# A change to a kernel

A Trainium2 kernel in raw Bass. Each change is traced through the code before it is run; then its result is given, and at the end why.

## The inputs

From the reference program:

~~~python
D_MODEL = 2048
BATCH = 1
SEQ = 512
DEPTH = 2
DEC_BATCH = 1
DEC_SEQ = 64
PAST_LEN = 256
CHUNK = 64
D_MIX = D_MODEL
HEAD_DIM = 128
D_LRU = D_MIX // 2
LRU_BLOCKS = 8
LRU_BLOCK = D_LRU // LRU_BLOCKS
CONV_W = 4
LRU_C = 8.0
D_BAND = D_MIX // 4
N_BAND_HEADS = D_BAND // HEAD_DIM
BAND_PAST_CHUNKS = 8
BAND_PAST = BAND_PAST_CHUNKS * CHUNK
REL_CLIP = 256
D_DSA = D_MIX - D_LRU - D_BAND
N_DSA_HEADS = D_DSA // HEAD_DIM
N_IDX_HEADS = 16
IDX_DIM = 64
TOPK_MAX = 256
Q_BLOCK = 128
ROPE_THETA = 500000.0
ROPE_FRAC = 4
EPS = 1e-6
NEG = -1e30
SPLITS = (D_LRU, D_LRU, D_BAND, D_BAND, D_BAND, D_BAND, D_DSA, D_DSA, D_DSA, D_DSA,
          N_IDX_HEADS * IDX_DIM, IDX_DIM, N_IDX_HEADS)
D_IN = sum(SPLITS)
kernel_name = 'hybrid_streaming_encoder_step'
_drawn_inputs = setup_inputs
def setup_inputs(seed: int = 0) -> dict:
    key = jax.random.key(seed)
    ks = jax.random.split(key, 32)
    f32 = jnp.float32
    def nrm(k, shape, s):
        return jax.random.normal(k, shape, f32) * s
    band_rows = min(BAND_PAST, PAST_LEN)
    return {
        'x_prompt': nrm(ks[0], (BATCH, SEQ, D_MODEL), 1.0),
        'x_sample': nrm(ks[1], (DEC_BATCH, DEC_SEQ, D_MODEL), 1.0),
        'c_prompt': nrm(ks[2], (BATCH, D_MODEL), 1.0),
        'c_sample': nrm(ks[3], (DEC_BATCH, D_MODEL), 1.0),
        'state_conv': nrm(ks[4], (DEPTH, DEC_BATCH, CONV_W - 1, D_LRU), 1.0),
        'state_lru': nrm(ks[5], (DEPTH, DEC_BATCH, D_LRU), 0.5),
        'cache_band_k': nrm(ks[6], (DEPTH, DEC_BATCH, band_rows, N_BAND_HEADS, HEAD_DIM), 1.0),
        'cache_band_v': nrm(ks[7], (DEPTH, DEC_BATCH, band_rows, N_BAND_HEADS, HEAD_DIM), 1.0),
        'cache_dsa_k': nrm(ks[8], (DEPTH, DEC_BATCH, PAST_LEN, N_DSA_HEADS, HEAD_DIM), 1.0),
        'cache_dsa_v': nrm(ks[9], (DEPTH, DEC_BATCH, PAST_LEN, N_DSA_HEADS, HEAD_DIM), 1.0),
        'cache_dsa_idx_k': nrm(ks[10], (DEPTH, DEC_BATCH, PAST_LEN, IDX_DIM), 1.0),
        'g_norm': 1.0 + nrm(ks[11], (DEPTH, D_MODEL), 0.02),
        'w_ada': nrm(ks[12], (DEPTH, D_MODEL, 3 * D_MODEL), 0.5 * D_MODEL ** -0.5),
        'b_ada': nrm(ks[13], (DEPTH, 3 * D_MODEL), 0.02),
        'w_in': nrm(ks[14], (DEPTH, D_MODEL, D_IN), D_MODEL ** -0.5),
        'conv_w': nrm(ks[15], (DEPTH, CONV_W, D_LRU), CONV_W ** -0.5),
        'conv_b': nrm(ks[16], (DEPTH, D_LRU), 0.02),
        'w_rg': nrm(ks[17], (DEPTH, LRU_BLOCKS, LRU_BLOCK, LRU_BLOCK), LRU_BLOCK ** -0.5),
        'b_rg': nrm(ks[18], (DEPTH, D_LRU), 0.02),
        'w_ig': nrm(ks[19], (DEPTH, LRU_BLOCKS, LRU_BLOCK, LRU_BLOCK), LRU_BLOCK ** -0.5),
        'b_ig': nrm(ks[20], (DEPTH, D_LRU), 0.02),
        'lru_lambda': jax.random.uniform(ks[21], (DEPTH, D_LRU), f32, 4.3, 9.0),
        'rel_bias': nrm(ks[22], (DEPTH, N_BAND_HEADS, 2 * REL_CLIP + 1), 0.5),
        'g_branch': 1.0 + nrm(ks[23], (DEPTH, D_MIX), 0.02),
        'w_out': nrm(ks[24], (DEPTH, D_MIX, D_MODEL), D_MIX ** -0.5),
        'g_final': 1.0 + nrm(ks[25], (D_MODEL,), 0.02),
    }
def setup_inputs(seed=0):
    import zlib
    import numpy as np
    out = dict(_drawn_inputs(seed))
    spreads = {}
    factors = {'b_rg': 8.0, 'b_ig': 7.882, 'g_branch': 6.601, 'g_final': 2.725}
    for name, (base, spread) in spreads.items():
        noise = np.random.default_rng([zlib.crc32(name.encode()), seed]).standard_normal(out[name].shape)
        drawn = base * np.exp(spread * noise) if base else spread * noise
        out[name] = __import__('jax').numpy.asarray(drawn.astype(out[name].dtype))
    for name, factor in factors.items():
        out[name] = (out[name] * factor).astype(out[name].dtype)
    return out
~~~

## The kernel

This version passes the check below. Parts that the changes do not touch are left out, as marked.

~~~python
from contextlib import ExitStack
import concourse.bass as bass
import numpy as np
from concourse import mybir
F32 = mybir.dt.float32
F32R = mybir.dt.float32r
BF16 = mybir.dt.bfloat16
ALU = mybir.AluOpType
ACT = mybir.ActivationFunctionType
AX = mybir.AxisListType
P = 128
D_MODEL, SEQ, DEC, PAST, DEPTH = 2048, 512, 64, 256, 2
# ... lines 13 to 16 left out
G = D_LRU // P
# ... lines 18 to 41 left out
KEYS = NEW_K + DEC
NS = PAST + DEC
W = SEQ + 3 + DEC + 1
S0 = SEQ + 3
WH = W // 2
# ... lines 47 to 54 left out
def build(nc, inp, out, scratch):
    with ExitStack() as ctx:
# ... lines 57 to 73 left out
        lbf = sb("lb", [P, 3 * 584])
        rope = sb("rope", [P, 2, T])
        ki_t = sb("ki_t", [P, KEYS])
# ... lines 77 to 98 left out
        sp_ = sb("sp", [P, 6, G])
# ... lines 100 to 111 left out
        q_t = [cut(T) for _ in range(2)]
        k_t = [cut(KEYS) for _ in range(2)]
        s_sb = [cut(512) for _ in range(2)]
# ... lines 115 to 118 left out
        cv = cut(2 * P).rearrange("p (b n) -> p b n", b=2)
        bias = cut(512)
        first = at
        p_t = [cut(512) for _ in range(2)]
        v_tok = cut(5 * P).rearrange("p (b n) -> p b n", b=5)
        k_tok = cut(5 * P).rearrange("p (b n) -> p b n", b=5)
        lb = [work[:, first + n * 584:first + (n + 1) * 584] for n in range(2)] \
            + [lbf[:, n * 584:(n + 1) * 584] for n in range(3)] \
            + [work[:, first + 2 * 584:first + 3 * 584]]
        vrow = acc[:, 0:2 * P].rearrange("p (a n) -> p a n", a=2)
        d_rot = lb[3]
        ada_w = work[:, :].rearrange("p (s k n) -> p s k n", s=4, k=KC)
        ada_row = [sqb[0:2, n, 0:AB] for n in (1, 2)]
        raw_flat = raw[:, :, :, :].rearrange("p c k n -> p (c k n)")
        XC = D_MODEL // 2
        x_row = [raw_flat[:, 0:XC], raw_flat[:, XC:2 * XC], lbf[:, 640:640 + XC],
# ... lines 135 to 140 stand in the diff
        x_old = [lb[n][:, 0:T] for n in (2, 3, 4)] + [qi_raw[:, :]]
        proj = [ctx.enter_context(nc.psum_tensor(f"proj{b}", [P, 2, 512], F32)) for b in range(2)]
        misc = ctx.enter_context(nc.psum_tensor("misc", [P, 4, 512], F32))
        s_ps = [misc[:, 0, :], misc[:, 1, :]]
        t_ps = misc[:, 2, :]
        o_ps = misc[:, 3, :]
        idx_ps = s_ps + [o_ps, t_ps]
        c_in = sem("c_in")
        const_in = sem("const_in")
        x_in = [sem(f"x_in{s}") for s in range(5)]
        xt_made = sem("xt_made")
        xt_read = sem("xt_read")
        x_kept = sem("x_kept")
        x_whole = sem("x_whole")
        c_row_made = sem("c_row_made")
        c_ready = sem("c_ready")
# ... lines 157 to 185 left out
        idx_made = sem("idx_made", 1)
# ... lines 187 to 202 left out
        hs_ready = sem("hs_ready", 1)
        sq_made = sem("sq_made")
        sq_used = sem("sq_used", 1)
        bias_in = sem("bias_in")
        ck_in = sem("ck_in")
        cv_in = sem("cv_in")
        ki_out = sem("ki_out", 16)
        tok_out = sem("tok_out", 16)
        stat_ready = sem("stat_ready")
        stat_out = sem("stat_out", 16)
        old_in = [sem(f"old_in{s}") for s in range(4)]
        rel_rows = sem("rel_rows")
        rel_out = sem("rel_out")
        lam_exp = sem("lam_exp")
        x_new = sem("x_new", 1)
        g_in = sem("g_in")
        yt_made = sem("yt_made")
        yt_read = sem("yt_read")
        y_out = [sem(f"y_out{s}") for s in range(2)]
# ... lines 222 to 228 stand in the diff
            return 3 + 8 * h + e + (0 if h < 5 else min(e + 1, 4) if h == 5 else 4)
        def tile_made(eng, l, t):
            hold(eng, chunks_used, chunk_no(l, t, 4))
        block = ctx.enter_context(nc.Block())
        def wide(ps, n=HALF):
            return ps[:, :, 0:n]
        def halves(ap):
            return ap.rearrange("p (a n) -> p a n", a=2)
        def q_cols(b):
            return slice(b * P, b * P + NQ[b])
        def key_cols(b):
            return slice(0, NK[b]) if b < 4 else slice(SEQ, KEYS)
        PARTS = ((0, SEQ, 0), (SEQ, T, 1))
        T_EV = 3 + 8 * 8 + 4
        SQ_U = 33
# ... lines 244 to 246 left out
        def _(sp):
            for s, n in started:
                sp.sem_inc(s, n)
            for dst, src in (
                (ident[:, :], inp["ident"]),
                (vrow[0:16, 0, :], inp["c_prompt"].rearrange("a (r p) -> (a r) p", p=P)),
                (vrow[16:32, 0, :], inp["c_sample"].rearrange("a (r p) -> (a r) p", p=P)),
            ):
                sp.dma_start(dst, src).then_inc(c_in, 16)
            for i in range(10):
                b, slot, cols = i // 2, i % 5, slice(i % 2 * XC, (i % 2 + 1) * XC)
                if i >= 5:
                    sp.wait_ge(xt_read, 2 * (i - 4))
                src = inp["x_prompt"][0, b * P:(b + 1) * P, cols] if b < 4 else inp["x_sample"][0][:, cols]
                sp.dma_start(x_row[slot][0:src.shape[0], :], src).then_inc(x_in[slot], 16)
            for dst, src in (
                (ones[:, :], inp["ones"]), (swap_i[:, :], inp["swap_i"]), (swap_d[:, :], inp["swap_d"]),
# ... lines 264 to 270 stand in the diff
                    ("b_ada", V1["b_ada"], ADA), ("g_norm", V1["g_norm"], KT),
                    ("conv_w", V1["conv_w"], 4 * G), ("conv_b", V1["conv_b"], G),
                    ("b_rg", V1["b_rg"], G), ("b_ig", V1["b_ig"], G), ("lru_lambda", V1["lam"], G),
                    ("g_branch", V2["g_branch"], KT), ("state_lru", V2["state_lru"], G),
                    ("state_conv", V2["state_conv"], 3 * G),
                )):
                    src = inp[name][l]
                    src = {1: lambda a: a.rearrange("(r p) -> r p", p=P),
                           2: lambda a: a.rearrange("a (r p) -> (a r) p", p=P),
                           3: lambda a: a.rearrange("a b (r p) -> (a b r) p", p=P)}[len(src.shape)](src)
                    sp.dma_start(vrow[row:row + rows, int(n > 6), :], src).then_inc(vec_in, 16)
                hold(sp, o_made, l * 40)
                hold(sp, tok_out, l * TOK)
                w_ada = inp["w_ada"][l].rearrange("(k p) n -> p k n", p=P)
                def load_ada(s, col):
                    sp.dma_start(ada_w[:, s], w_ada[:, s * KC:(s + 1) * KC, bass.ds(col, AB)])\
                        .then_inc(ada_in[s], 16)
                for s in range(4):
                    load_ada(s, 0)
                with sp.Fori(1, ADA_BLOCKS) as j:
                    for s in range(4):
                        hold(sp, ada_used, (l * ADA_BLOCKS + j) * 4 + (s - 3))
                        load_ada(s, j * AB)
                sp.dma_start(rope[:, :, :], inp["rope_i"]).then_inc(rope_in, 16)
                sp.dma_start(ci[:, :, :], inp["cache_dsa_idx_k"][l, 0].rearrange("(b p) n -> p b n", p=P))\
                    .then_inc(ci_in, 16)
                w_in = inp["w_in"][l].rearrange("(k p) n -> p k n", p=P)
                w_out = inp["w_out"][l].rearrange("(k p) n -> p k n", p=P)
                def load(w, t, col, width=P, cs=range(4)):
                    for c in cs:
                        hold(sp, lo_ready, chunk_no(l, t, c) + 1 - RING)
                        sp.dma_start(raw[:, c, :, 0:width],
                                     w[:, c * KC:(c + 1) * KC, bass.ds(col, width)]).then_inc(raw_in[c], 16)
# ... lines 304 to 310 stand in the diff
                    sp.dma_start(w_rg[:, :], inp["w_rg"][l, g]).then_inc(gate_w_in, 16)
                    sp.dma_start(w_ig[:, :], inp["w_ig"][l, g]).then_inc(gate_w_in, 16)
                def load_head_extras(h, values):
                    kind = "band" if h < HEADS else "dsa"
                    if values:
                        hold(sp, o_made, (l * 8 + h) * 5)
                    else:
                        hold(sp, y_neg, (l * 8 + h) * 5)
                        if h < HEADS:
                            sp.dma_start(bias, scratch["windows"][l * HEADS + h]).then_inc(bias_in, 16)
                    src = inp[f"cache_{kind}_{'v' if values else 'k'}"][l, 0, :, h % HEADS, :]
                    sp.dma_start(cv if values else ck, src.rearrange("(b p) n -> p b n", p=P))\
                        .then_inc(cv_in if values else ck_in, 16)
                for h in range(8):
                    load(w_in, HEAD + 4 * h, head_col(h, 0))
                    if h > 0:
# ... lines 327 to 344 left out
                with sp.Fori(1, 4) as jj:
# ... lines 346 to 349 left out
            hold(sp, o_made, DEPTH * 40)
# ... lines 351 to 358 left out
            hold(sp, tok_out, DEPTH * TOK)
            hold(sp, ki_out, DEPTH * 32)
            hold(sp, stat_out, DEPTH * 64)
            sp.wait_ge(x_kept, 64 + DEPTH * KT * 16)
        @block.gpsimd
        def _(pool):
            pool.wait_ge(c_ready, 1)
            pool.wait_ge(xt_read, 20)
            pool.tensor_tensor(sqx, xy[:, 0, :], xy[:, 0, :], ALU.mult)
            for k in range(1, KT):
                pool.tensor_tensor(sq[:, :], xy[:, k, :], xy[:, k, :], ALU.mult)
                pool.drain()
                pool.tensor_tensor(sqx, sqx, sq[:, :], ALU.add)
                pool.drain()
            pool.drain().then_inc(x_whole, 1)
            def lower(l, base, k0=0, k1=KT):
                for k in range(k0, k1):
                    if k % 2 == 0:
                        pool.wait_ge(h_split, l * 2 * KT + base + k + 1)
                        pool.tensor_tensor(act_lo[:, k, :], xy[:, k, :], act_hi[:, k, :].bitcast(F32),
                                           ALU.subtract).then_inc(h_low_g, 1)
            def split(l, t, width=P, cs=range(4)):
                for c in cs:
                    pool.wait_ge(hi_ready, chunk_no(l, t, c) + 1)
# ... lines 383 to 389 stand in the diff
                    split(l, t)
                lower(l, KT, 0, G + HEADS)
                split(l, OUT + 1, cs=(0, 1, 2))
                lower(l, KT, G + HEADS, KT)
                split(l, OUT + 1, cs=(3,))
                with pool.Fori(OUT + 2, TILES) as t:
                    split(l, t)
        @block.tensor
        def _(pe):
            pe.wait_ge(c_in, 48)
            pe.transpose(proj[0][:, 0, 0:32], vrow[0:32, 0, :], ident[0:32, 0:32]).then_inc(vec_made, 1)
            for b in range(5):
                n = P if b < 4 else DEC
                for k4 in range(4):
                    e = 4 * b + k4
                    slot = e // 2 % 5
                    pe.wait_ge(x_in[slot], 16 * (e // 10 + 1))
                    if e >= 4:
                        pe.wait_ge(xt_read, e - 3)
                    for k in range(4):
                        c = (e % 2 * 4 + k) * P
                        m = pe.transpose(misc[:, e % 4, k * P:k * P + n], x_row[slot][0:n, c:c + P],
                                         ident[0:n, 0:n])
                    m.then_inc(xt_made, 1)
            def sum_squares(ps, src):
                for half in range(2):
                    m = pe.matmul(ps[:, half, 0:HALF], ones[:, :], src[:, half * HALF:(half + 1) * HALF],
                                  start=True, stop=True)
# ... lines 418 to 424 stand in the diff
                        hold(pe, ada_in[s], (l * ADA_BLOCKS + j + 1) * 16)
                        for kk in range(KC):
                            k = s * KC + kk
                            m = pe.matmul(s_ps[n][0:2, :], sc[:, k, :], ada_w[:, s, kk, :],
                                          start=(k == 0), stop=(k == KT - 1))
                        m.then_inc(ada_used, 1)
                def turn_modulation(j, n):
                    hold(pe, ada_read, l * ADA_BLOCKS + j + 1)
                    for i in range(AB // P):
                        m = pe.matmul(t_ps[:, bass.ds(j * 8 + 2 * i, 2)], ada_row[n][:, i * P:(i + 1) * P],
                                      ident[0:2, 0:2], start=True, stop=True)
                    m.then_inc(ada_turned, 1)
                modulate(0, 0)
                hold(pe, vec_in, (l + 1) * 160)
                pe.transpose(t_ps[:, 0:P], vrow[:, 0, :], ident[:, :])
                pe.transpose(o_ps[:, 0:48], vrow[0:48, 1, :], ident[0:48, 0:48]).then_inc(vec_made, 1)
# ... lines 441 to 446 left out
                with pe.Fori(0, 2) as i:
# ... lines 448 to 451 left out
                with pe.Fori(2, GATE // 2) as i:
# ... lines 453 to 459 left out
                def chunks(t, b, use, cs, width=P, acts=None):
                    for c in cs:
# ... lines 462 to 467 left out
                        for kk in range(KC):
                            k = c * KC + kk
                            for half in range(2):
                                cols = slice(half * HALF, (half + 1) * HALF)
                                dst = proj[b][0:width, half, 0:HALF]
# ... lines 473 to 476 left out
                            for half in range(2):
                                cols = slice(half * HALF, (half + 1) * HALF)
                                m = pe.matmul(proj[b][0:width, half, 0:HALF], w_lo[:, c, kk, 0:width],
                                              act_hi[:, k, cols], start=False, stop=(k == KT - 1))
                        m.then_inc(chunks_used, 1)
                def swap(t_evac, b, perm, src, n, keys=False):
# ... lines 483 to 485 left out
                    for half, at_, a, z in parts:
                        m = pe.matmul(proj[b][0:n, half, at_:at_ + z - a], perm, src[0:n, a:z],
# ... lines 488 to 491 left out
                def scores(q, first=False):
                    hold(pe, roped, l * 17 + q + 2)
                    for e, (b, hh) in enumerate((b, hh) for b in (1, 2, 3, 4) for hh in range(2)):
                        hold(pe, idx_read, l * 64 + (8 * q + e - 3 if not first or e > 3 else 0))
                        rows = slice(64 * hh, 64 * hh + 64)
                        pe.matmul(idx_ps[e % 4][0:NQ[b], 0:NK[b]], qi_rot[rows, q_cols(b)],
                                  ki_t[rows, key_cols(b)], start=True, stop=True).then_inc(idx_made, 1)
# ... lines 499 to 514 left out
                def query_tile(q, b, use, first=False):
                    chunks(QI + q, b, use, (0, 1))
                    swap(QI - 1 + q, 1 - b, swap_i[:, :], qi_raw, P)
                    chunks(QI + q, b, use, (2, 3))
                    if first:
                        hold(pe, ki_ready, l + 1)
                        hold(pe, t_read, l * T_EV + 2)
                    scores(q - 1, first)
                query_tile(1, 0, 1, True)
                with pe.Fori(0, 3) as it:
                    query_tile(2 * it + 2, 1, it + 1)
                    query_tile(2 * it + 3, 0, it + 2)
                def gates(g):
                    hold(pe, gates_read, l * G + g)
                    hold(pe, conv_ready, l * G + g + 1)
                    hold(pe, gate_w_in, (l * G + g + 1) * 32)
# ... lines 531 to 537 stand in the diff
                    if not first:
                        gates(g - 1)
                    chunks(LRU + 2 * g, 1, g + 4, (1,))
                    if first:
                        swap(QI + 7, 0, swap_i[:, :], qi_raw, P)
                    chunks(LRU + 2 * g, 1, g + 4, (2, 3))
                    if first:
                        scores(7)
                        hold(pe, idx_read, (l + 1) * 64)
# ... lines 547 to 553 stand in the diff
                    def score(b):
                        if b < 2:
                            hold(pe, s_read, l * 40 + 5 * h)
                        else:
                            hold(pe, s_read, l * 40 + 5 * h + b - 1)
                        pe.matmul(s_ps[b % 2][0:NQ[b], 0:NK[b]], q[:, q_cols(b)], k[:, key_cols(b)],
                                  start=True, stop=True).then_inc(s_made, 1)
                    def turn(b, e):
                        t_event(t_no(h, e))
                        hold(pe, p_ready, l * 40 + 5 * h + b + 1)
                        for j in range(0, NK[b], P):
                            n = min(P, NK[b] - j)
                            m = pe.transpose(t_ps[0:n, j:j + NQ[b]], s_sb[b % 2][0:NQ[b], j:j + n],
                                             ident[0:NQ[b], 0:NQ[b]])
                        m.then_inc(t_made, 1)
                    def mix(b, e):
# ... lines 570 to 625 left out
                for h in range(9):
                    for s in range(8):
# ... lines 628 to 632 left out
                        if h == 6 and s < 4:
                            hold(pe, sq_used, l * SQ_U + G + HEADS)
# ... lines 635 to 652 left out
                for half in range(2):
                    hold(pe, sq_used, l * SQ_U + KT + half)
                    pe.matmul(misc[:, half, 0:HALF], ones[:, :], sqb[:, 2, half * HALF:(half + 1) * HALF],
                              start=True, stop=True).then_inc(ss_made, 1)
                    if half == 0:
# ... lines 658 to 662 left out
                with pe.Fori(1, KT // 2) as jj:
                    out_tile(2 * jj, 1, jj + OUT // 2)
                    out_tile(2 * jj + 1, 0, jj + OUT // 2 + 1)
            hold(pe, x_new, DEPTH * KT)
            for b in range(5):
# ... lines 668 to 676 left out
                if b == 0:
                    pe.wait_ge(x_whole, DEPTH + 1)
                    hold(pe, bank_free[0], DEPTH * USES[0])
# ... lines 680 to 684 left out
        def _(act):
            act.wait_ge(c_row_made, 1)
            act.activation(sq[:, 0:32], vec0[:, 0:32], ACT.Tanh, scale=0.5).then_inc(c_row_made, 1)
            def square(u, src, ready, value):
                hold(act, ready, value)
                hold(act, sq_used, u)
                act.activation(sq[:, :], src, ACT.Square).then_inc(sq_made, 1)
            act.wait_ge(rel_rows, 1)
            act.wait_ge(ada_used, 8)
            act.dma_start(scratch["rows"], lbf[0:8, 0:640]).then_inc(rel_out, 16)
            act.wait_ge(rel_out, 16)
            act.dma_start(scratch["windows"], bass.AP(scratch["rows"].tensor, 0, [[640, 8], [1, P], [1, 512]]))\
                .then_inc(rel_out, 16)
            act.wait_ge(rel_out, 32)
            act.dma_start(scratch["windows"][:, 0:CHUNK, 0:CHUNK], inp["blocked"]).then_inc(rel_out, 16)
            act.wait_ge(xt_read, 20)
            for c in range(4):
                act.wait_ge(ada_used, 8 + 4 * c)
# ... lines 703 to 709 stand in the diff
                act.activation(sp_[:, 0, :], sp_[:, 0, :], ACT.Exp, scale=-1.0)
                act.drain().then_inc(lam_exp, 1)
                def root(r, n):
                    hold(act, ms_ready, l * 3 + n + 1)
                    act.activation(r, r, ACT.Sqrt).then_inc(r_ready, 1)
                def upper(t, cs, width=P, more=0):
                    for c in cs:
                        hold(act, raw_in[c], (l * TILES + t + 1) * 16)
                        hold(act, chunks_used, chunk_no(l, t, c) + 1 - RING + more)
                        act.activation(w_hi[:, c, :, 0:width], raw[:, c, :, 0:width], ACT.Copy)\
                            .then_inc(hi_ready, 1)
                root(r_x, 0)
                for k in range(KT):
                    hold(act, norm_x, l * 2 * KT + k + 1)
                    act.activation(act_hi[:, k, :], xy[:, k, :], ACT.Copy).then_inc(h_split, 1)
                def take(t, b, pairs, free):
# ... lines 726 to 741 left out
                t_take(0, [(ki_t[64 * n:64 * n + 64, SEQ:NEW_K], t_ps[0:64, 0:2 * P]) for n in range(2)])
                upper(QI + 1, (2, 3))
                hold(act, roped, l * 17 + 1)
                for n in range(2):
                    act.activation(ki_t[64 * n:64 * n + 64, 0:SEQ], qi_raw[0:64, 0:SEQ], ACT.Copy)
                    act.activation(ki_t[64 * n:64 * n + 64, NEW_K:KEYS], qi_raw[0:64, SEQ:T], ACT.Copy)
# ... lines 748 to 759 left out
                def relus(q, first=False):
                    for e, (b, hh) in enumerate((b, hh) for b in (1, 2, 3, 4) for hh in range(2)):
                        hold(act, idx_made, l * 64 + 8 * q + e + 1)
# ... lines 763 to 768 left out
                    relus(q - 1, first)
                query_tile(1, 0, True)
                with act.Fori(0, 3) as it:
                    query_tile(2 * it + 2, 1)
                    query_tile(2 * it + 3, 0)
                def take_input(g):
                    tile_made(act, l, LRU + 2 * g)
                    hold(act, conv_ready, l * G + g)
                    hold(act, pad_ready, l + 1)
                    take(LRU, 1, [(lb[0][:, 3:3 + HALF], proj[1][:, 0, 0:HALF]),
                                  (lb[0][:, 3 + HALF:3 + SEQ], proj[1][:, 1, 0:SEQ - HALF]),
                                  (lb[0][:, S0 + 3:S0 + 3 + DEC], proj[1][:, 1, SEQ - HALF:HALF])], True)
                def take_gate_path(t, b, n):
                    tile_made(act, l, t)
                    hold(act, zs_ready, l * 16 + n)
                    act.activation(halves(z_t[:, :]), wide(proj[b]), ACT.Tanh, scale=0.5)
                    act.drain().then_inc(evac, 1)
                def gates(g):
                    hold(act, gates_made, l * G + g + 1)
                    hold(act, hs_ready, l * G + g)
                    for n in range(2):
                        act.activation(lb[2 + n][:, 0:W].rearrange("p (a n) -> p a n", a=2),
                                       misc[:, 2 * n:2 * n + 2, 0:WH], ACT.Tanh, scale=0.5,
                                       bias=hb[:, n, bass.ds(g, 1)])
                    act.drain().then_inc(gates_read, 1)
                    act.activation(lb[4][:, 0:W], lb[2][:, 0:W], ACT.Tanh,
                                   scale=sp_[:, 4, bass.ds(g, 1)], bias=sp_[:, 4, bass.ds(g, 1)])
                    act.activation(lb[5][:, 0:W], lb[2][:, 0:W], ACT.Exp,
                                   scale=sp_[:, 5, bass.ds(g, 1)], bias=sp_[:, 5, bass.ds(g, 1)])
                    act.drain()
                    act.activation(lb[2][:, 0:W], lb[4][:, 0:W], ACT.Sqrt)
                    act.drain().then_inc(root_made, 1)
                def square_states(g):
                    hold(act, hs_ready, l * G + g + 1)
                    hold(act, sq_used, l * SQ_U + g)
                    act.activation(sq[:, 0:SEQ], lb[4][:, 0:SEQ], ACT.Square)
                    act.activation(sq[:, SEQ:T], lb[4][:, S0:S0 + DEC], ACT.Square)
                    act.drain().then_inc(sq_made, 1)
                def recurrent_block(g, first=False):
                    upper(LRU + 1 + 2 * g, (0, 1))
                    if not first:
                        gates(g - 1)
                    upper(LRU + 1 + 2 * g, (2, 3))
                    take_input(g)
                    if first:
                        relus(7)
                    upper(LRU + 2 + 2 * g, (0, 1))
                    if not first:
                        square_states(g - 1)
# ... lines 818 to 824 stand in the diff
                    kind = "band" if h < HEADS else "dsa"
                    def exp(b):
                        hold(act, y_neg, l * 40 + 5 * h + b + 1)
                        x = s_sb[b % 2][0:NQ[b], 0:NK[b]]
                        act.activation(x, x, ACT.Exp, scale=-1.0, bias=nmx[0:NQ[b], b % 2:b % 2 + 1],
                                       accum_out=rsum[0:NQ[b], b % 2:b % 2 + 1])
                        act.drain().then_inc(exp_made, 1)
                    def take_turned(b, e):
                        hold(act, o_made, l * 40 + 5 * h + max(b - 1, 0))
                        if b < 4:
                            t_take(t_no(h, e), [(p_t[b % 2][:, 0:NK[b]], t_ps[:, 0:NK[b]])])
                        else:
                            t_take(t_no(h, e), [
                                (p_t[0][:, 0:2 * P].rearrange("p (b n) -> p b n", b=2)[:, :, 0:DEC],
                                 t_ps[:, 0:2 * P].rearrange("p (b n) -> p b n", b=2)[:, :, 0:DEC]),
                                (p_t[0][0:DEC, 2 * P:2 * P + DEC], t_ps[0:DEC, 2 * P:2 * P + DEC])])
# ... lines 841 to 870 left out
                    elif s == 7:
                        take_turned(4, 7)
                        hold(act, o_read_v, l * 16 + 2 * h + 1)
                        hold(act, sq_used, l * SQ_U + G + h)
# ... lines 875 to 937 left out
                def root_third(half):
                    hold(act, ss_made, l * 3 + 2 + half)
                    act.activation(r_b[2][:, half * HALF:(half + 1) * HALF], misc[:, half, 0:HALF], ACT.Sqrt,
# ... lines 941 to 946 left out
                def out_tile(j, last=False, first=False):
                    if not last and not first:
                        upper(OUT + 1 + j, range(4))
                    square(l * SQ_U + KT + 1 + j, xy[:, j, :] if isinstance(j, int)
                           else xy[:, bass.ds(j, 1), :].rearrange("p a n -> p (a n)"),
                           x_new, l * KT + j + 1)
                    act.dma_start(scratch["x_keep"][l + 1, :, j], xy[:, j, :] if isinstance(j, int)
# ... lines 954 to 956 left out
                with act.Fori(1, KT - 1) as j:
                    out_tile(j)
                out_tile(KT - 1, True)
            act.wait_ge(ms_ready, DEPTH * 3 + 1)
# ... lines 961 to 964 left out
        def _(dve):
# ... lines 966 to 986 left out
                    dve.tensor_copy(xy[:, 4 * k4:4 * k4 + 4, b * P:b * P + n],
                                    misc[:, e % 4, :].rearrange("p (k n) -> p k n", k=4)[:, :, 0:n])\
                        .then_inc(xt_read, 1)
            dve.wait_ge(const_in, CONSTS * 16)
            for n in range(2):
                dve.tensor_scalar(lbf[0:8, 384 + n * P:384 + (n + 1) * P], ones[0:8, :], lbf[0:8, 383:384],
                                  None, ALU.mult)
            dve.drain().then_inc(rel_rows, 1)
            def add_squares(dst, u, a=0, z=T):
                hold(dve, sq_made, u + 1)
                tt(dst[:, a:z], dst[:, a:z], sq[:, a:z], ALU.add)
                dve.drain().then_inc(sq_used, 1)
            def mean_square(ps, dst, n, value):
                hold(dve, ss_made, value)
                dve.tensor_scalar(halves(dst), wide(ps), 1.0 / n, EPS, ALU.mult, ALU.add)
# ... lines 1002 to 1008 stand in the diff
                dve.drain().then_inc(vec_ready, 1)
                dve.tensor_scalar(hg[:, :], vec2[:, 0:KT], 0.5, None, ALU.mult)
                dve.tensor_scalar(hb[:, :, :], vec1[:, V1["b_rg"]:V1["lam"]]
                                  .rearrange("p (a g) -> p a g", a=2), 0.5, None, ALU.mult)
                def read_modulation(j, n):
                    hold(dve, ada_used, (l * ADA_BLOCKS + j + 1) * 4)
                    hold(dve, ada_turned, l * ADA_BLOCKS + j - 1)
                    dve.tensor_copy(ada_row[n], s_ps[n][0:2, :]).then_inc(ada_read, 1)
                with dve.Fori(0, 2) as i:
                    for n in range(2):
                        read_modulation(2 * i + n, n)
                e_, z_, z2, p_, m_ = (sp_[:, n, :] for n in range(5))
                hold(dve, lam_exp, l + 1)
                dve.tensor_scalar(z_, e_, 2.0, None, ALU.add)
                dve.tensor_scalar(m_, vec1[:, V1["lam"]:], -1.0, 0.0, ALU.mult, ALU.max)
# ... lines 1024 to 1080 left out
                dve.memset(lb[0][:, 0:3], 0.0)
                dve.memset(lb[0][:, S0 + 3 + DEC:W + 4], 0.0)
                dve.memset(lb[0][:, S0:S0 + 3], 0.0)
# ... lines 1084 to 1098 left out
                def query(q, b, first=False):
                    if not first:
                        hold(dve, idx_made, l * 64 + 8 * q)
# ... lines 1102 to 1116 left out
                with dve.Fori(0, 3) as it:
# ... lines 1118 to 1126 left out
                    dve.memset(acc[0:CHUNK, end - CHUNK:end], NEG)
                dve.drain()
                def best(blocks, rows):
                    for n, b in enumerate(blocks):
                        dve.max(top8[0:rows, n, :], acc[0:rows, ACC[b]:ACC[b] + NK[b]])
                    dve.drain()
                    for n, b in enumerate(blocks):
                        a = acc[0:rows, ACC[b]:ACC[b] + NK[b]]
                        dve.match_replace(a, top8[0:rows, n, :], a, TAKEN)
                    dve.drain()
                def col(v, base, g):
                    return v[:, bass.ds(base + g, 1)]
                def convolve(g):
                    state = vec2[:, V2["state_conv"]:V2["state_conv"] + 3 * G]\
                        .rearrange("p (j g) -> p j g", g=G)
                    dve.tensor_copy(lb[0][:, S0:S0 + 3], state[:, :, bass.ds(g, 1)]
# ... lines 1143 to 1149 stand in the diff
                                    x[:, S0 + DEC:S0 + DEC + 3])
                    dve.tensor_scalar(y, x[:, 0:W], col(vec1, V1["conv_w"], g), col(vec1, V1["conv_b"], g),
                                      ALU.mult, ALU.add)
                    for j in range(1, CONV_W):
                        dve.drain()
                        stt(y, x[:, j:j + W], col(vec1, V1["conv_w"] + j * G, g), y, ALU.mult, ALU.add)
                    dve.drain().then_inc(conv_ready, 1)
                def gate_path(t, b, dst):
                    hold(dve, evac, l * OUT + t + 1)
                    stt(halves(dst), halves(z_t[:, :]), 1.0, wide(proj[b]), ALU.add, ALU.mult)
                    dve.drain().then_inc(bank_free[b], 1)
                    dve.drain().then_inc(zs_ready, 1)
                def tile(v, j):
                    if isinstance(j, int):
                        return v[:, j, :]
# ... lines 1165 to 1171 stand in the diff
                    dve.drain()
                    dve.tensor_scalar(a, t, -1.0, 1.0, ALU.mult, ALU.add)
                    stt(s, s, 0.5, ti, ALU.mult, ALU.mult)
                    dve.drain()
                    dve.tensor_tensor_scan(t[:, 0:SEQ], a[:, 0:SEQ], s[:, 0:SEQ], 0.0, ALU.mult, ALU.add)
                    dve.tensor_tensor_scan(t[:, S0:S0 + DEC], a[:, S0:S0 + DEC], s[:, S0:S0 + DEC],
                                           col(vec2, V2["state_lru"], g), ALU.mult, ALU.add)
                    dve.drain().then_inc(hs_ready, 1)
                    dve.tensor_copy(stat[:, 3, bass.ds(g, 1)], t[:, SEQ - 1:SEQ])
                    dve.tensor_copy(stat[:, 7, bass.ds(g, 1)], t[:, S0 + DEC - 1:S0 + DEC])
                    y = tile(xy, g)
                    for a_, z_, at_ in ((0, SEQ, 0), (SEQ, T, S0)):
                        stt(y[:, a_:z_], t[:, at_:at_ + z_ - a_], col(hg, 0, g), y[:, a_:z_],
# ... lines 1185 to 1198 stand in the diff
                        turned = t_no(h - 1, 7) if b < 2 else t_no(h, {2: 2, 3: 3, 4: 5}[b])
                        hold(dve, t_made, l * T_EV + turned + 1)
                        hold(dve, s_made, l * 40 + 5 * h + b + 1)
                        if h >= HEADS:
                            mask = selm[0:NQ[b], SEL[b]:SEL[b] + NK[b]]
                        elif b < 4:
                            mask = bias[:, 0:NK[b]][:, ::-1]
                        else:
                            mask = bias[0:DEC, CHUNK:CHUNK + NS][:, ::-1]
                        x = s_sb[b % 2][0:NQ[b], 0:NK[b]]
                        stt(x, s_ps[b % 2][0:NQ[b], 0:NK[b]], -SCALE, mask, ALU.mult, ALU.subtract)
                        dve.drain().then_inc(s_read, 1)
                        dve.tensor_reduce(nmx[0:NQ[b], b % 2:b % 2 + 1], x, AX.X, ALU.min)
                        dve.drain().then_inc(y_neg, 1)
                    def normalise(b):
                        hold(dve, exp_made, l * 40 + 5 * h + b + 1)
# ... lines 1215 to 1231 left out
                    elif s in (7, 8):
# ... lines 1233 to 1237 left out
                        if h == 7:
                            add_squares(sqb[:, 2, :], l * SQ_U + G + s, a, z)
                        elif s == 8:
                            add_squares(sqb[:, 1 + h // HEADS, :], l * SQ_U + G + h)
                def invert_rms(half):
                    hold(dve, r_ready, l * 5 + 4 + half)
                    r = r_b[2][:, half * HALF:(half + 1) * HALF]
# ... lines 1245 to 1252 left out
                for h in range(9):
                    for s in range(8):
# ... lines 1255 to 1258 left out
                        if h == 0 and s == 3:
                            for _ in range(TOPK_S // 8):
                                best((4,), DEC)
# ... lines 1262 to 1306 left out
                def out_tile(j, jj, s, first=False):
# ... lines 1308 to 1311 left out
                    for half, a, z, w in ((0, 0, HALF, 0), (1, HALF, SEQ, 0), (1, SEQ, T, 1)):
                        gate = mod[:, 2 * KT + j, w:w + 1] if isinstance(j, int) else \
                            mod[:, bass.ds(2 * KT + j, 1), w:w + 1].rearrange("p a n -> p (a n)")
                        stt(x[:, a:z], proj[b][:, half, a - half * HALF:z - half * HALF], gate,
# ... lines 1316 to 1318 left out
                    add_squares(sqx, l * SQ_U + KT + 1 + j)
                for s in range(4):
                    out_tile(s, 0, s, first=s == 0)
                with dve.Fori(1, 4) as jj:
# ... lines 1323 to 1325 left out
            dve.wait_ge(ss_made, DEPTH * 3 + 1)
# ... lines 1327 to 1334 left out
            dve.wait_ge(r_ready, DEPTH * 5 + 1)
# ... lines 1336 to 1348 left out
_OUTS = {
    "y_prompt": (1, SEQ, D_MODEL), "y_sample": (1, DEC, D_MODEL),
    "p_conv": (DEPTH, 1, CONV_W - 1, D_LRU), "p_lru": (DEPTH, 1, D_LRU),
    "p_band_k": (DEPTH, 1, SEQ, HEADS, HD), "p_band_v": (DEPTH, 1, SEQ, HEADS, HD),
    "p_dsa_k": (DEPTH, 1, SEQ, HEADS, HD), "p_dsa_v": (DEPTH, 1, SEQ, HEADS, HD),
    "p_dsa_idx_k": (DEPTH, 1, SEQ, IDX_DIM),
    "s_conv": (DEPTH, 1, CONV_W - 1, D_LRU), "s_lru": (DEPTH, 1, D_LRU),
    "s_band_k": (DEPTH, 1, DEC, HEADS, HD), "s_band_v": (DEPTH, 1, DEC, HEADS, HD),
    "s_dsa_k": (DEPTH, 1, DEC, HEADS, HD), "s_dsa_v": (DEPTH, 1, DEC, HEADS, HD),
    "s_dsa_idx_k": (DEPTH, 1, DEC, IDX_DIM),
}
def _rotary(rows, group, width):
    pos = np.concatenate([np.arange(SEQ), PAST + np.arange(DEC)]).astype(np.float32)
    half = width // 2
    inv = np.float32(ROPE_THETA) ** (-np.arange(half, dtype=np.float32) / np.float32(half))
# ... lines 1364 to 1366 left out
    for r in range(0, rows, group):
        table[r:r + half, 0] = table[r + half:r + width, 0] = np.cos(ang)
        table[r:r + half, 1] = -np.sin(ang)
        table[r + half:r + width, 1] = np.sin(ang)
# ... lines 1371 to 1384 left out
def kernel(**inputs):
# ... lines 1386 to 1397 left out
    scratch = {
        "rows": nc.dram_tensor("rel_rows", (8, 640), F32, kind="Internal").ap(),
        "windows": nc.dram_tensor("rel_windows", (8, P, 512), F32, kind="Internal").ap(),
        "x_keep": nc.dram_tensor("x_keep", (DEPTH + 1, P, KT, T), F32, kind="Internal").ap(),
# ... lines 1402 to 1405 left out
~~~

## The check

Each version is built for the chip and then run in the instruction-level simulator with its race detector on. The run must end, and the outputs must be finite and agree with the reference within bounds. A version can fail by a data race, a semaphore race, a deadlock, NaN or inf, wrong values, a read of memory that it has not written, or a refusal by the build. The simulator fills memory that was never written with NaN and refuses most reads of bytes that still belong to an earlier tile.

## Change 1, to the kernel above

~~~diff
--- before.py
+++ after.py
@@ -135,6 +135,7 @@
                  rope[:, :, :].rearrange("p a n -> p (a n)")[:, 0:XC], acc[:, 2 * P:2 * P + XC]]
         g_row = work[:, 0:D_MODEL]
         y_row = [work[:, 2048 + 2048 * j:4096 + 2048 * j] for j in range(2)]
+        conv_y = (lb[1], ki_t[:, 0:584])
         r_x = lb[2][:, 0:T]
         r_b = [lb[n][:, 0:T] for n in (2, 4, 3)]
         z_t = qi_raw
@@ -222,7 +223,8 @@
         ticks = sem("ticks")
         def hold(eng, s, value):
             eng.wait_ge(s, value + start[s.name])
-            eng.sem_inc(ticks, 1)
+            if not isinstance(value, int):
+                eng.sem_inc(ticks, 1)
         def chunk_no(l, t, c):
             return l * CHUNKS + t * 4 + c
         def t_no(h, e):
@@ -264,7 +266,7 @@
                 (lbf[0:8, 0:384], inp["rel_bias"].rearrange("l h n -> (l h) n")[:, REL - P + 1:]),
             ):
                 sp.dma_start(dst, src).then_inc(const_in, 16)
-            with sp.Fori(0, DEPTH) as l:
+            for l in range(DEPTH):
                 hold(sp, vec_made, l + 1)
                 hold(sp, norm_x, l * 2 * KT)
                 for n, (name, row, rows) in enumerate((
@@ -304,7 +306,7 @@
                 load(w_in, KI, COL_KI, 80)
                 with sp.Fori(0, 8) as q:
                     load(w_in, QI + q, COL_QI + q * P)
-                with sp.Fori(0, G) as g:
+                for g in range(G):
                     load(w_in, LRU + 2 * g, COL_XA + g * P)
                     load(w_in, LRU + 1 + 2 * g, COL_ZA + g * P)
                     hold(sp, gates_made, l * G + g)
@@ -383,7 +385,7 @@
                     pool.tensor_tensor(w_lo[:, c, :, 0:width], raw[:, c, :, 0:width],
                                        w_hi[:, c, :, 0:width].bitcast(F32), ALU.subtract)\
                         .then_inc(lo_ready, 1)
-            with pool.Fori(0, DEPTH) as l:
+            for l in range(DEPTH):
                 lower(l, 0)
                 split(l, KI, 80)
                 with pool.Fori(1, OUT + 1) as t:
@@ -418,7 +420,7 @@
                 m.then_inc(ss_made, 1)
             pe.wait_ge(xt_read, 20)
             pe.wait_ge(c_ready, 1)
-            with pe.Fori(0, DEPTH) as l:
+            for l in range(DEPTH):
                 def modulate(j, n):
                     hold(pe, ada_read, l * ADA_BLOCKS + j - 1)
                     for s in range(4):
@@ -531,7 +533,8 @@
                     for n, w in enumerate((w_rg, w_ig)):
                         for half in range(2):
                             m = pe.matmul(misc[:, 2 * n + half, 0:WH], w[:, :],
-                                          lb[1][:, half * WH:(half + 1) * WH], start=True, stop=True)
+                                          conv_y[g % 2][:, half * WH:(half + 1) * WH],
+                                          start=True, stop=True)
                     m.then_inc(gates_made, 1)
                 def recurrent_block(g, first=False):
                     chunks(LRU + 2 * g, 1, g + 4, (0,))
@@ -547,7 +550,7 @@
                         t_event(2)
                     chunks(LRU + 1 + 2 * g, 0, g + 5, range(4))
                 recurrent_block(0, True)
-                with pe.Fori(1, G) as g:
+                for g in range(1, G):
                     recurrent_block(g)
                 def head_side(h, s):
                     q, k = q_t[h % 2], k_t[h % 2]
@@ -703,7 +706,7 @@
                 act.dma_start(scratch["x_keep"][0][:, c * KC:(c + 1) * KC], xy[:, c * KC:(c + 1) * KC, :])\
                     .then_inc(x_kept, 16)
             act.wait_ge(rel_out, 48)
-            with act.Fori(0, DEPTH) as l:
+            for l in range(DEPTH):
                 hold(act, vec_ready, l + 1)
                 act.activation(sp_[:, 0, :], vec1[:, V1["lam"]:], ACT.Abs)
                 act.drain()
@@ -818,7 +821,7 @@
                     upper(LRU + 2 + 2 * g, (2, 3))
                     take_gate_path(LRU + 1 + 2 * g, 0, g)
                 recurrent_block(0, True)
-                with act.Fori(1, G) as g:
+                for g in range(1, G):
                     recurrent_block(g)
                 def head_side(h, s):
                     q, k = q_t[h % 2], k_t[h % 2]
@@ -1002,7 +1005,7 @@
                 dve.drain()
                 dve.reciprocal(dst, dst)
                 dve.drain().then_inc(ms_ready, 1)
-            with dve.Fori(0, DEPTH) as l:
+            for l in range(DEPTH):
                 hold(dve, vec_made, l + 2)
                 dve.tensor_copy(vec1[:, :], t_ps[:, 0:P])
                 dve.tensor_copy(vec2[:, :], o_ps[:, 0:48])
@@ -1143,7 +1146,7 @@
                                     .rearrange("p j a -> p (j a)"))
                     hold(dve, evac, l * OUT + LRU + 2 * g + 1)
                     dve.drain()
-                    x, y = lb[0], lb[1][:, 0:W]
+                    x, y = lb[0], conv_y[g % 2][:, 0:W]
                     dve.tensor_copy(stat[:, 0:3, bass.ds(g, 1)].rearrange("p j a -> p (j a)"),
                                     x[:, SEQ:SEQ + 3])
                     dve.tensor_copy(stat[:, 4:7, bass.ds(g, 1)].rearrange("p j a -> p (j a)"),
@@ -1165,7 +1168,8 @@
                     return v[:, bass.ds(j, 1), :].rearrange("p a n -> p (a n)")
                 def recur(g):
                     hold(dve, root_made, l * G + g + 1)
-                    x, s, ti, t, a = (lb[n][:, 0:W] for n in (1, 2, 3, 4, 5))
+                    x = conv_y[g % 2][:, 0:W]
+                    s, ti, t, a = (lb[n][:, 0:W] for n in (2, 3, 4, 5))
                     stt(s, a, 1.0, s, ALU.add, ALU.mult)
                     stt(t, a, 1.0, t, ALU.add, ALU.mult)
                     stt(ti, ti, 1.0, x, ALU.add, ALU.mult)
@@ -1185,14 +1189,16 @@
                             ALU.mult, ALU.mult)
                     add_squares(sqb[:, 0, :], l * SQ_U + g)
                 def recurrent_block(g, first=False):
+                    for _ in range(2):
+                        best((1, 2, 3), P)
+                    if g == 1:
+                        hold(dve, idx_made, (l + 1) * 64)
+                    convolve(g)
                     if not first:
                         recur(g - 1)
-                    convolve(g)
-                    for _ in range(2):
-                        best((1, 2, 3), P)
                     gate_path(LRU + 1 + 2 * g, 0, tile(xy, g))
                 recurrent_block(0, True)
-                with dve.Fori(1, G) as g:
+                for g in range(1, G):
                     recurrent_block(g)
                 def head_side(h, s):
                     def logits(b):
~~~

### Trace

1. The diff, hunk by hunk.
 - `conv_y = (lb[1], ki_t[:, 0:584])`: a second home for the convolution result, in the indexer key buffer.
 - `hold`: `ticks` is incremented only when the value is not an int.
 - sp, pool, pe, act and dve: `Fori(0, DEPTH)` becomes `range(DEPTH)`. Every `g` loop over recurrent blocks becomes `range` too.
 - PE `gates`: the moving operand is `conv_y[g % 2]` instead of `lb[1]`.
 - DVE `convolve`: `y` is `conv_y[g % 2][:, 0:W]`. `recur`: `x` comes from the same tuple.
 - DVE `recurrent_block`: order is now `best` twice, at g = 1 a hold on `idx_made`, `convolve(g)`, `recur(g-1)`, `gate_path`. Before, it was `recur(g-1)`, `convolve(g)`, `best`, `gate_path`.

2. Shapes of the new tuple. W = 512 + 3 + 64 + 1 = 580 and WH = 290, so PE reads columns 0:290 and 290:580 and DVE writes 0:580. `ki_t` is `[P, KEYS]`, and KEYS exceeds SEQ + DEC = 576 by the 256 past keys, since `ki_t[.., SEQ:NEW_K]` takes `t_ps[0:64, 0:2 * P]`. So KEYS = 832 and 584 columns fit. All operands start at partition 0, and no space is added.

3. Loops turned into Python. `tile` has a branch for int `j`; `bass.ds(g, 1)`, `inp[name][l]` and `scratch["windows"][l * HEADS + h]` all take ints. Arithmetic for wait values is unchanged. No printed line waits on `ticks`, so dropping some increments lifts no printed order. This closes for the printed lines.

4. Is `ki_t` free when `convolve(1)` writes it? Its readers are the index matmuls, `ki_t[rows, key_cols(b)]`, each `.then_inc(idx_made, 1)`. Eight queries of eight give 64 per layer, and DVE executes `hold(dve, idx_made, (l + 1) * 64)` before `convolve(1)`: 64 for l = 0, 128 for l = 1. `scores(7)` is in PE block 0, so the hold cannot depend on block 1. The ACT copies into `ki_t` precede those matmuls through the chain that let them run. Any other reader would be in the left-out lines.

5. Is `conv_y` overwritten too early? `convolve(2)` writes `lb[1]`, last read by PE `gates(0)` and DVE `recur(0)`. `recur(0)` runs in DVE block 1 after `root_made` reaches l*G + 1, and that comes from ACT `gates(0)`, which held `gates_made` at 1. So both reads are past. At g = 7, `ki_t` was last read for g = 5, and `recur(5)` ran in block 6. The double buffer itself holds.

6. Does the new order deadlock? At g = 3, DVE `convolve(3)` needs `evac` from ACT `take_input(3)`, which follows ACT `gates(2)`. That holds `hs_ready` at l*G + 2, from `recur(1)` in DVE block 2, already done, and `gates_made` 3, which needs `conv_ready` 3 from `convolve(2)`, also in block 2. Then `recur(2)` needs `root_made` 3, given by the same `gates(2)`. `square_states(2)` needs `hs_ready` 3, and `add_squares` needs its `sq_made`; both come before `take_gate_path(3)`. No cycle.

7. Which orders did the old sequence supply through `conv_ready`? Old: `convolve(g)` came after all of `recur(g-1)` on DVE, so `conv_ready` l*G + g + 1 covered every access of `recur(g-1)`. PE `gates(g)` holds that value, and ACT `gates(g)` holds PE's `gates_made`. Now `conv_ready` g + 1 fires before `recur(g-1)` starts. Question: does ACT `gates(g)` write anything that `recur(g-1)` still touches?

8. Take g = 2. ACT `gates(2)` holds `gates_made` 3 and `hs_ready` 2, the latter from `recur(1)`. It writes `lb[2]`, `lb[3]`, then `act.activation(lb[4][:, 0:W], lb[2][:, 0:W], ACT.Tanh, ...)`, then `lb[5]`. In `recur(1)`, `t` is `lb[4]`. The line `dve.drain().then_inc(hs_ready, 1)` stands after the scans but before
 `dve.tensor_copy(stat[:, 3, ...], t[:, SEQ - 1:SEQ])`, the copy at S0 + DEC - 1, and two `stt(y..., t[:, ...], ...)`. Those four read `lb[4]` after the increment. `lb[2]`, `lb[3]` and `lb[5]` are finished before it, so `hs_ready` covers them but not `lb[4]`.

9. Is there another edge from those four reads to ACT `gates(2)`, which sits in ACT block 3? DVE increments after the reads, in turn:
 - `sq_used` from `add_squares(.., l * SQ_U + 1)`: the next ACT wait needing it is `square_states(2)`, value l*SQ_U + 2, after `gates(2)` on ACT.
 - `bank_free[0]` and `zs_ready` from `gate_path` of block 2: ACT needs that `zs_ready`, l*16 + 3, in `take_gate_path` of block 3, after `gates(2)`. PE needs that bank for the bank-0 tile of block 3, which follows `gates(2)` on PE.
 - `conv_ready` 4 from `convolve(3)`: it needs `take_input(3)`, after `gates(2)` on ACT.
 Earlier ACT waits do not help: `take_gate_path` of block 2 holds `zs_ready` l*16 + 2, from DVE block 1; `square_states(1)` holds `hs_ready` 2, and `sq_used` only at l*SQ_U + 1, from `recur(0)`. `gates(2)` on PE holds `gates_read` 2, `conv_ready` 3 and `gate_w_in`; none follows `recur(1)`'s tail. The `upper` calls wait on `chunks_used`, and of the banks PE's chunks that they count need only bank 0 of DVE block 1 and bank 1, freed by ACT.

10. So the write of `lb[4]` by ACT `gates(g)` and the tail reads of `lb[4]` by DVE `recur(g-1)` have no ordering chain, from g = 1 on in printed blocks. The engines are independent processors, joined only by semaphores, as the Trainium skill's architecture page says. In time the tail is normally over long before, since a block of matmuls lies between, so values would likely stay right; the missing order remains.

11. Weighing. The shapes, the `ki_t` handover and the wait counts close. The swap of `convolve` and `recur` removes the one chain that protected `lb[4]` after `hs_ready`. A detector that requires order rather than luck should report ACT against DVE on `lb[4]` in layer 0, before any later effect. The residual doubt is the left-out lines and whether the detector sees an overlap that timing hides. The forecast is a data race.

Verdict before the run: it fails with a data race (chance of passing: 14 in 100).

### Result

The version failed with a data race.

~~~text
RaceCondition: Single-core race (core 0)
WRITE(lb) without proper synchronization with prior op READ(lb) which is DVE instruction #281, but this WRITE is only synchronized with DVE instructions through #278.
Prior Instruction I-20975 : DVE TensorScalarPtr out=[dt.float32@xy_set:[[9216, 128], [1, 512]]] in=[dt.float32@lb_set+1168:[[1752, 128], [1, 512]], dt.float32@hg_set:[[16, 128], [1, 1]], dt.float32@xy_set:[[9216, 128], [1, 512]]] op0=AluOpType.mult reverse0=False op1=AluOpType.mult reverse1=False apply_transpose=False is_tensor_scalar_addr=False is_scalar_tensor_tensor=True is_tensor_tensor_scan=False negate_second_output=False 
Current Instruction I-16935 : ACT Activation out=[dt.float32@lb_set+1168:[[1752, 128], [1, 580]]] in=[dt.float32@lb_set:[[1752, 128], [1, 580]], dt.float32@sp_set+33:[[48, 128], [1, 1]], dt.float32@sp_set+33:[[48, 128], [1, 1]], 0] func=ActivationFunctionType.Tanh 
~~~

## Trying a fix

Steps 8 to 10 found it: the ACT Tanh write at `lb_set+1168` is `lb[4]` in `gates(1)`; DVE #281 is the first `stt` of `recur(0)`'s tail. Synchronization reaches only #278, so `hs_ready` must follow both tail `stt` calls.

~~~diff
--- before.py
+++ after.py
@@ -1181,5 +1181,5 @@
                     dve.tensor_tensor_scan(t[:, S0:S0 + DEC], a[:, S0:S0 + DEC], s[:, S0:S0 + DEC],
                                            col(vec2, V2["state_lru"], g), ALU.mult, ALU.add)
-                    dve.drain().then_inc(hs_ready, 1)
+                    dve.drain()
                     dve.tensor_copy(stat[:, 3, bass.ds(g, 1)], t[:, SEQ - 1:SEQ])
                     dve.tensor_copy(stat[:, 7, bass.ds(g, 1)], t[:, S0 + DEC - 1:S0 + DEC])
@@ -1188,4 +1188,5 @@
                         stt(y[:, a_:z_], t[:, at_:at_ + z_ - a_], col(hg, 0, g), y[:, a_:z_],
                             ALU.mult, ALU.mult)
+                    dve.drain().then_inc(hs_ready, 1)
                     add_squares(sqb[:, 0, :], l * SQ_U + g)
                 def recurrent_block(g, first=False):
~~~

`gates(g)` holds `hs_ready`, which now follows all four tail reads of `lb[4]`; the drain after the scans stays, and the count per block is unchanged. The increment still precedes `add_squares`, whose `sq_made` needs it through `square_states`, so no cycle appears. The convolution order and double buffer stay. The remaining risk is a left-out reader of `ki_t` or a later race at the head handover. Chance of passing: 84 in 100.

The patched version passed the check.

The patched version passed, so the simulator run confirms the longer wait; it was not run on a chip. The patch cures the fault with slightly more order than needed: `square_states(g)`, which only reads `lb[4]`, now also waits for the tail and loses that overlap. "`hs_ready` must follow both tail `stt` calls" is too strong: ACT `gates(g)` could instead hold `sq_used` at `l * SQ_U + g`, which `add_squares` raises after the tail. The call of `gates` for the last block stands in the left-out lines.

## Why change 1 failed

The deciding rule, from the Trainium skill's architecture page, is that engines are ordered only by semaphores.

The early increment also stands in the kernel before the change. There `recur(g - 1)` came before `convolve(g)`, so `conv_ready`, then PE's `gates_made`, ordered the tail before ACT `gates(g)`. Whether the two accesses would ever overlap on a chip is not run.

The trace in hindsight. The forecast of a data race was right, and for the real cause. Steps 8 and 9 decided it and hold: the first placed the reads after the increment, the second closed the other chains. The example was g = 2; the message names the g = 1 case, which step 10 included.

The result settles the doubt of step 11 whether the detector would object. The failing run does not show that the `ki_t` handover of step 4 is sound; the patched version keeps it and passed, which supports it in the simulator. Step 3 leaves waits on `ticks`, and step 4 readers of `ki_t`, open in the left-out lines. Step 10's "normally over long before" is an estimate, not run.

To carry over. When a change moves one engine's work ahead of a call that used to precede a semaphore increment, list every access of that call standing after the increment that the other engine still waits for (here `hs_ready`, not the later `sq_used`), and find for each buffer another engine reuses the wait that still covers it.
